# A change to a kernel

A Trainium2 kernel in Tile. Each change is traced through the code before it is run; then its result is given, and at the end why.

## The inputs

From the reference program:

~~~python
D_MODEL = 1024
BATCH = 1
SEQ = 1024
DEPTH = 1
CTX_LEN = 256
GRID_W = 64
ATTN_HEADS = 4
ATTN_HEAD_DIM = 64
ATTN_V_DIM = 2 * ATTN_HEAD_DIM
ATTN_QK_W = ATTN_HEADS * 2 * ATTN_HEAD_DIM
ATTN_V_W = ATTN_HEADS * ATTN_V_DIM
CONV_W = 512
CONV_K = 3
MIX_W = ATTN_V_W + CONV_W
PROJ_W = 2 * ATTN_QK_W + ATTN_V_W + 3 * CONV_W
Q_BLOCK = 128
ROPE_BASE = 10000.0
ROT_AXIS = ATTN_HEAD_DIM // 2
N_EXPERTS = 16
CAP_FACTOR = 2
D_EXPERT = 1024
EPS = 1e-6
kernel_name = "hybrid_diffattn_shortconv_ecmoe_dit"
_drawn_inputs = setup_inputs
def setup_inputs(seed: int = 0) -> dict:
    key = jax.random.key(seed)
    ks = jax.random.split(key, 24)
    f32 = jnp.float32
    nrm = lambda k, shape, s: jax.random.normal(k, shape, f32) * s
    gain = lambda k: 1.0 + 0.05 * jax.random.normal(k, (DEPTH, D_MODEL), f32)
    return {
        "x": nrm(ks[0], (BATCH, SEQ, D_MODEL), 1.0),
        "c": nrm(ks[1], (BATCH, D_MODEL), 1.0),
        "ctx": nrm(ks[2], (BATCH, CTX_LEN, D_MODEL), 1.0),
        "c_ctx": nrm(ks[3], (D_MODEL,), 1.0),
        "w_ada": nrm(ks[4], (DEPTH, D_MODEL, 6 * D_MODEL), 0.5 * D_MODEL ** -0.5),
        "b_ada": nrm(ks[5], (DEPTH, 6 * D_MODEL), 0.01),
        "norm_pre_mix": gain(ks[6]),
        "norm_post_mix": gain(ks[7]),
        "norm_pre_ffn": gain(ks[8]),
        "norm_post_ffn": gain(ks[9]),
        "w_in": nrm(ks[10], (DEPTH, D_MODEL, PROJ_W), D_MODEL ** -0.5),
        "conv_w": nrm(ks[11], (DEPTH, CONV_K, CONV_W), CONV_K ** -0.5),
        "lambda_q1": nrm(ks[12], (DEPTH, ATTN_HEAD_DIM), 0.1),
        "lambda_k1": nrm(ks[13], (DEPTH, ATTN_HEAD_DIM), 0.1),
        "lambda_q2": nrm(ks[14], (DEPTH, ATTN_HEAD_DIM), 0.1),
        "lambda_k2": nrm(ks[15], (DEPTH, ATTN_HEAD_DIM), 0.1),
        "subln_g": 1.0 + 0.05 * jax.random.normal(ks[16], (DEPTH, ATTN_V_DIM), f32),
        "w_out": nrm(ks[17], (DEPTH, MIX_W, D_MODEL), MIX_W ** -0.5),
        "w_router": nrm(ks[18], (DEPTH, D_MODEL, N_EXPERTS), D_MODEL ** -0.5),
        "w_gate": nrm(ks[19], (DEPTH, N_EXPERTS, D_MODEL, D_EXPERT), D_MODEL ** -0.5),
        "w_up": nrm(ks[20], (DEPTH, N_EXPERTS, D_MODEL, D_EXPERT), D_MODEL ** -0.5),
        "w_down": nrm(ks[21], (DEPTH, N_EXPERTS, D_EXPERT, D_MODEL), D_EXPERT ** -0.5),
    }
def setup_inputs(seed=0):
    import zlib
    import numpy as np
    out = dict(_drawn_inputs(seed))
    spreads = {}
    factors = {'norm_post_ffn': 3.813,
     'lambda_q1': 2.726,
     'lambda_q2': 8.0,
     'lambda_k2': 3.059,
     'subln_g': 3.413}
    for name, (base, spread) in spreads.items():
        noise = np.random.default_rng([zlib.crc32(name.encode()), seed]).standard_normal(out[name].shape)
        drawn = base * np.exp(spread * noise) if base else spread * noise
        out[name] = __import__('jax').numpy.asarray(drawn.astype(out[name].dtype))
    for name, factor in factors.items():
        out[name] = (out[name] * factor).astype(out[name].dtype)
    return out
~~~

## The kernel

This version passes the check below.

~~~python
import math
from contextlib import ExitStack
import numpy as np
import concourse.bass as bass
import concourse.tile as tile
from concourse import bacc, bass_isa, mybir
from concourse.bass_utils import run_bass_kernel_spmd
F32 = mybir.dt.float32
F32R = mybir.dt.float32r
BF = mybir.dt.bfloat16
I32 = mybir.dt.int32
AF = mybir.ActivationFunctionType
OP = mybir.AluOpType
AX = mybir.AxisListType
PSUM = bass.MemoryType.PSUM
DRAM = bass.MemoryType.DRAM
P = 128
D = 1024
T = 1024
NCTX = 256
NK = T + NCTX
H = 4
E = 16
CAP = 128
KT = 8
EPS = 1e-6
LAM_INIT = 0.8 - 0.6 * math.exp(-0.3 * 0)
SWAP = list(range(16, 32)) + list(range(16))
RAW = 6
KW = 4 * NK
NPA = 25
NPB = 14
NSP = 4
F0 = 24
FA = 6
FB = 4
def consts():
    f = np.float32
    inv = f(10000.0) ** (-np.arange(0, 32, 2, dtype=f) / f(32))
    t = np.arange(T)
    row = (t // 64).astype(f)
    col = (t % 64).astype(f)
    ar = row[:, None] * inv[None, :]
    ac = col[:, None] * inv[None, :]
    ang = np.concatenate([ar, ar, ac, ac], axis=-1).astype(np.float64)
    sign = np.where(np.arange(64) % 32 < 16, -1.0, 1.0)
    cos = np.tile(np.cos(ang).T, (2, 1)).astype(f)
    sin = np.tile((np.sin(ang) * sign).T, (2, 1)).astype(f)
    p = np.arange(P)
    import ml_dtypes
    bf = ml_dtypes.bfloat16
    tri = (p[:, None] < p[None, :]).astype(bf)
    tok = np.zeros((P, KT, 2), bf)
    tok[:, :, 0] = (np.arange(KT) * P)[None, :]
    tok[:, :, 1] = p[:, None]
    return {
        "rope": np.ascontiguousarray(np.stack([cos, sin], 1)),
        "ident": np.eye(P, dtype=f),
        "iota": np.tile(np.arange(P, dtype=f), (P, 1)),
        "tri": tri,
        "tok": tok,
    }
def prep(x, c, ctx, c_ctx, w_ada, b_ada, norm_pre_mix, norm_post_mix, norm_pre_ffn,
         norm_post_ffn, w_in, conv_w, lambda_q1, lambda_k1, lambda_q2, lambda_k2,
         subln_g, w_out, w_router, w_gate, w_up, w_down):
    a = np.asarray
    A = {}
    A["x"] = a(x)[0]
    A["ctx"] = a(ctx)[0]
    A["cv"] = np.stack([a(c)[0], a(c_ctx)]).reshape(2, KT, P).transpose(2, 1, 0)
    wa = a(w_ada)[0]
    A["wa1"] = wa[:, :2 * D].reshape(KT, P, 2 * D).transpose(1, 0, 2)
    A["wa2"] = wa[:, 2 * D:].reshape(KT, P, 4, D).transpose(2, 1, 0, 3)
    A["b2"] = np.tile(a(b_ada)[0, None, :2 * D], (2, 1))
    A["bF"] = a(b_ada)[0, :2 * D].reshape(2, KT, P).transpose(2, 1, 0)
    A["bR"] = a(b_ada)[0, 2 * D:].reshape(4, 1, D)
    A["npm"] = a(norm_pre_mix)[0].reshape(KT, P).T
    A["nrow"] = np.stack([a(norm_post_mix)[0], a(norm_pre_ffn)[0], a(norm_post_ffn)[0]]).reshape(3, 1, D)
    wi = a(w_in)[0]
    wb = wi.reshape(KT, P, 24, P).transpose(2, 1, 0, 3)
    A["wF"] = np.concatenate([wb[:8], wb[12:]], 0)
    A["wV"] = wi[:, 1024:1536].reshape(KT, P, 512).transpose(1, 0, 2)
    A["cw"] = a(conv_w)[0].reshape(3, 4, P).transpose(2, 1, 0)
    A["lam"] = np.concatenate([a(lambda_q1), a(lambda_q2), a(lambda_k1), a(lambda_k2)], 1)
    A["sg"] = a(subln_g)[0].reshape(P, 1)
    A["wO"] = a(w_out)[0].reshape(KT, P, D).transpose(1, 0, 2)
    A["wr"] = a(w_router)[0].reshape(KT, P, E).transpose(1, 0, 2)
    we = np.empty((E, 6, P, KT, 512), np.float32)
    g = a(w_gate)[0].reshape(E, KT, P, 2, 512).transpose(0, 3, 2, 1, 4)
    u = a(w_up)[0].reshape(E, KT, P, 2, 512).transpose(0, 3, 2, 1, 4)
    we[:, 0:4:2] = g
    we[:, 1:4:2] = u
    we[:, 4:6] = a(w_down)[0].reshape(E, 2, 4, P, D).transpose(0, 1, 3, 2, 4).reshape(E, 2, P, KT, 512)
    A["we"] = we
    A.update(consts())
    return {k: np.ascontiguousarray(v) for k, v in A.items()}
def build(tc, nc, I, out, dbg=None):
    V, S, G, PE, SY = nc.vector, nc.scalar, nc.gpsimd, nc.tensor, nc.sync
    dbg = dbg or {}
    EN = mybir.EngineType
    def f(ap):
        return ap.bitcast(F32)
    def split(hi, lo, src):
        S.activation(hi, src, AF.Copy)
        V.tensor_sub(lo, src, f(hi))
    def mm3(ps, wh, wl, mh, ml, first, last):
        PE.matmul(ps, wh, mh, start=first, stop=False)
        PE.matmul(ps, wh, ml, start=False, stop=False)
        PE.matmul(ps, wl, mh, start=False, stop=last)
    es = ExitStack()
    with es:
        es.enter_context(tc.manual_schedule(engines={EN.PE, EN.SP}))
        cp = es.enter_context(tc.tile_pool(name="cp", bufs=1))
        sm = es.enter_context(tc.tile_pool(name="sm", bufs=4))
        dr = es.enter_context(tc.tile_pool(name="dr", bufs=1, space=DRAM))
        pgA = es.enter_context(tc.tile_pool(name="pgA", bufs=NPA))
        psB = es.enter_context(tc.tile_pool(name="psB", bufs=3, space=PSUM))
        def pool(stack, name, bufs=1, **kw):
            return stack.enter_context(tc.tile_pool(name=name, bufs=bufs, reuse_waits="tile", **kw))
        def page(p, name, dt=F32, shape=(P, D)):
            return p.tile(list(shape), dt, name=name, tag="pg")
        def bank(shape, name):
            return psB.tile(list(shape), F32, name=name, tag="b")
        def rsqrt(ss, n, w=1):
            z = sm.tile([P, 5, w], F32, name=f"nz{w}")
            x, i, y, nh, t = (z[:, k, :] for k in range(5))
            i = i.bitcast(I32)
            V.tensor_scalar(x, ss, 1.0 / n, EPS, op0=OP.mult, op1=OP.add)
            V.tensor_scalar(i, x.bitcast(I32), 1, None, op0=OP.logical_shift_right)
            V.tensor_scalar(y.bitcast(I32), i, -1.0, float(0x5F3759DF), op0=OP.mult, op1=OP.add)
            V.tensor_scalar(nh, x, -0.5, None, op0=OP.mult)
            for _ in range(3):
                if w == 1:
                    V.scalar_tensor_tensor(t, y, nh[:, 0:1], y, op0=OP.mult, op1=OP.mult)
                else:
                    V.tensor_mul(t, y, y)
                    V.tensor_mul(t, t, nh)
                V.scalar_tensor_tensor(y, t, 1.5, y, op0=OP.add, op1=OP.mult)
            return y
        qS = [dr.tile([KT, P, 2, 2, P], F32, name=f"qS{h}") for h in range(H)]
        kS = [dr.tile([P, 2, NK], F32, name=f"kS{h}") for h in range(H)]
        vS = dr.tile([H, P, 2, 10, P], F32, name="vS")
        mS = dr.tile([KT, P, 2, KT, P], F32, name="mS")
        bS = dr.tile([4, 1, D], F32, name="bS")
        xnS = dr.tile([T, D], F32, name="xnS")
        ffS = dr.tile([T, D], F32, name="ffS")
        def const(n, shape, dt=F32, eng=SY):
            t = cp.tile(shape, dt, name=n)
            eng.dma_start(out=t, in_=I[n])
            return t
        cv = const("cv", [P, KT, 2])
        npm = const("npm", [P, KT])
        ident = const("ident", [P, P])
        ones = cp.tile([P, 1], F32, name="ones")
        V.memset(ones, 1.0)
        onesr = cp.tile([P, P], F32R, name="onesr")
        V.tensor_copy(out=onesr, in_=ones.to_broadcast([P, P]))
        onesb = cp.tile([P, P], BF, name="onesb")
        V.memset(onesb, 1.0)
        silu = cp.tile([P, KT, 2], F32, name="silu")
        sg_ = cp.tile([P, KT, 2], F32, name="sgm")
        S.activation(sg_, cv, AF.Exp, scale=-1.0)
        V.tensor_scalar(sg_, sg_, 1.0, None, op0=OP.add)
        V.reciprocal(sg_, sg_)
        V.tensor_mul(silu, cv, sg_)
        aF = cp.tile([P, KT, 2], F32, name="aF")
        shF = cp.tile([P, KT, 2], F32, name="shF")
        xh, xl = [], []
        eP = ExitStack()
        psA = pool(eP, "psA0", 5, space=PSUM)
        def acc(name="acc"):
            return psA.tile([P, 512], F32, name=name, tag="acc")
        e1 = ExitStack()
        xcp = pool(e1, "xcp")
        ch = [xcp.tile([P, NCTX], F32R, name=f"ch{k}") for k in range(KT)]
        cl = [xcp.tile([P, NCTX], F32R, name=f"cl{k}") for k in range(KT)]
        def wblock(cb):
            raw = page(pgA, "wraw", shape=(P, KT, P))
            SY.dma_start(out=raw, in_=I["wF"][cb])
            wh = page(pgA, "wh", F32R, (P, KT, P))
            wl = page(pgA, "wl", F32R, (P, KT, P))
            split(wh, wl, raw)
            return wh, wl
        e0 = ExitStack()
        wap = pool(e0, "wa", 3)
        xp = pool(e0, "xp")
        jp = pool(e0, "jp", 2)
        mrow = jp.tile([2, 2 * D], F32, name="mrow", bufs=1)
        SY.dma_start(out=mrow, in_=I["b2"])
        pm = [acc("pmod") for _ in range(4)]
        for kk in range(KT):
            w = wap.tile([P, 2 * D], F32, name="wa")
            SY.dma_start(out=w, in_=I["wa1"][:, kk, :])
            for q in range(4):
                PE.matmul(pm[q][0:2, :], silu[:, kk, :], w[:, q * 512:q * 512 + 512], start=(kk == 0),
                          stop=(kk == KT - 1))
        for q in range(4):
            sl = slice(q * 512, q * 512 + 512)
            V.tensor_add(mrow[:, sl], pm[q][0:2, :], mrow[:, sl])
        pmT = bank([P, 2, KT, 2], "pmT")
        for wh in range(2):
            for kt in range(KT):
                o = (wh * KT + kt) * P
                PE.transpose(out=pmT[:, wh, kt, :], in_=mrow[:, o:o + P], identity=ident[0:2, 0:2])
        V.tensor_copy(out=shF, in_=pmT[:, 0])
        V.scalar_tensor_tensor(aF, pmT[:, 1], 1.0, npm[:, :, None].to_broadcast([P, KT, 2]), op0=OP.add, op1=OP.mult)
        for kt in range(KT):
            xh.append(page(pgA, f"xh{kt}", F32R))
            xl.append(page(pgA, f"xl{kt}", F32R))
        xt = {}
        def load_x(grp):
            w = len(grp)
            ss = sm.tile([P, w], F32, name=f"ssx{w}")
            for j, i in enumerate(grp):
                xt[i] = xp.tile([P, D], F32, name=f"x{i}")
                src = I["x"][i * P:(i + 1) * P, :] if i < 8 else I["ctx"][(i - 8) * P:(i - 7) * P, :]
                SY.dma_start(out=xt[i], in_=src)
                junk = jp.tile([P, D], BF, name="junk")
                S.activation(junk, xt[i], AF.Square, accum_out=ss[:, j:j + 1])
            r = rsqrt(ss, D, w)
            for j, i in enumerate(grp):
                V.tensor_scalar(xt[i], xt[i], r[:, j:j + 1], None, op0=OP.mult)
        def xpose(i0, n, ci, hi, lo, kt):
            ps = bank([P, 512], "pT")
            for j in range(n):
                PE.transpose(out=ps[:, j * P:(j + 1) * P], in_=xt[i0 + j][:, kt * P:(kt + 1) * P], identity=ident)
            w = n * P
            full = jp.tile([P, 512], F32, name="full")
            S.activation(full[:, :w], ps[:, :w], AF.Identity, bias=shF[:, kt, ci:ci + 1], scale=aF[:, kt, ci:ci + 1])
            split(hi, lo, full[:, :w])
        def proj(ps, w, hf):
            sl = slice(hf * 512, hf * 512 + 512)
            for kt in range(KT):
                mm3(ps, w[0][:, kt, :], w[1][:, kt, :], xh[kt][:, sl], xl[kt][:, sl], kt == 0, kt == KT - 1)
        load_x((0, 1, 2, 3))
        wk = wblock(4)
        wq = wblock(0)
        load_x((4, 5, 6, 7))
        load_x((8, 9))
        for kt in range(KT):
            xpose(0, 4, 0, xh[kt][:, 0:512], xl[kt][:, 0:512], kt)
        a0 = [acc() for _ in range(5)]
        proj(a0[0], wk, 0)
        for kt in range(4):
            xpose(4, 4, 0, xh[kt][:, 512:1024], xl[kt][:, 512:1024], kt)
        proj(a0[2], wq, 0)
        for kt in range(4, 8):
            xpose(4, 4, 0, xh[kt][:, 512:1024], xl[kt][:, 512:1024], kt)
        proj(a0[1], wk, 1)
        for kt in range(KT):
            xpose(8, 2, 1, ch[kt], cl[kt], kt)
        proj(a0[3], wq, 1)
        for kt in range(KT):
            mm3(a0[4][:, :NCTX], wk[0][:, kt, :], wk[1][:, kt, :], ch[kt], cl[kt], kt == 0, kt == KT - 1)
        e0.close()
        ap = pool(e1, "a1", 2)
        cst = pool(e1, "ropec")
        vp = pool(e1, "wv", 9)
        acp = pool(e1, "acp")
        w5 = wblock(5)
        rope = cst.tile([P, 2, T], F32, name="rope")
        SY.dma_start(out=rope, in_=I["rope"])
        def put(src, hi, lo, scale=None):
            if scale is None:
                split(hi, lo, src)
            else:
                S.activation(hi, src, AF.Copy, scale=scale)
                V.scalar_tensor_tensor(lo, src, scale, f(hi), op0=OP.mult, op1=OP.subtract)
        def rot(ps, c0):
            t1 = ap.tile([P, 512], F32, name="t1")
            t2 = ap.tile([P, 512], F32, name="t2")
            V.tensor_mul(t1, ps, rope[:, 0, c0:c0 + 512])
            V.stream_shuffle(t2, ps, SWAP)
            V.tensor_mul(t2, t2, rope[:, 1, c0:c0 + 512])
            V.tensor_add(t1, t1, t2)
            return t1
        def hilo():
            return ap.tile([P, 512], F32R, name="hi"), ap.tile([P, 512], F32R, name="lo")
        def put_q(h, ps, c0):
            t1 = rot(ps, c0)
            hi, lo = hilo()
            put(t1, hi, lo, 0.125)
            t0 = c0 // P
            for m in range(2):
                a = slice(m * 64, m * 64 + 64)
                for r in range(2):
                    for j, x in enumerate((hi, lo)):
                        S.dma_start(out=qS[h][t0:t0 + 4, r * 64:r * 64 + 64, m, j, :].rearrange("t p e -> p t e"),
                                    in_=f(x[a, :]).rearrange("p (t e) -> p t e", e=P))
        def put_k(h, src, c0, n):
            hi, lo = hilo()
            put(src, hi[:, :n], lo[:, :n])
            for m in range(2):
                for j, x in enumerate((hi, lo)):
                    S.dma_start(out=kS[h][j * 64:j * 64 + 64, m, c0:c0 + n], in_=f(x[m * 64:m * 64 + 64, :n]))
        for hf in range(2):
            put_k(0, rot(a0[hf], hf * 512), NCTX + hf * 512, 512)
        put_k(0, a0[4][:, :NCTX], 0, NCTX)
        for hf in range(2):
            put_q(0, a0[2 + hf], hf * 512)
        bcw = {"G1": 0, "S2": None, "A2": 1, "G2": 2}
        def rows():
            for v, n in enumerate(("G1", "S2", "A2", "G2")):
                a = acp.tile([P, D], F32, name="rowacc")
                G.memset(a, 0.0)
                G.dma_start(out=a[0:1, :], in_=I["bR"][v])
                for k in range(KT):
                    w = acp.tile([P, D], F32, name="wa2", tag="w2", bufs=3)
                    G.dma_start(out=w, in_=I["wa2"][v, :, k, :])
                    V.scalar_tensor_tensor(a, w, silu[:, k, 0:1], a, op0=OP.mult, op1=OP.add)
                    yield
                row = acp.tile([P, D], F32, name="row")
                G.partition_all_reduce(row, a, P, bass_isa.ReduceOp.add)
                row = row[0:1, :]
                if n == "A2":
                    G.tensor_scalar(row, row, 1.0, None, op0=OP.add)
                if bcw[n] is not None:
                    nr = acp.tile([1, D], F32, name="nr", tag="w2", bufs=3)
                    G.dma_start(out=nr, in_=I["nrow"][bcw[n]])
                    G.tensor_mul(row, row, nr)
                G.dma_start(out=bS[v], in_=row)
        rowgen = rows()
        def block(cb, w=None):
            wh, wl = w or wblock(cb)
            for _ in range(3):
                next(rowgen, None)
            h = cb % 4
            for hf in range(2):
                ps = acc()
                c0 = hf * 512
                for kt in range(KT):
                    mm3(ps, wh[:, kt, :], wl[:, kt, :], xh[kt][:, c0:c0 + 512], xl[kt][:, c0:c0 + 512], kt == 0,
                        kt == KT - 1)
                if cb < 4:
                    put_q(h, ps, c0)
                else:
                    put_k(h, rot(ps, c0), NCTX + c0, 512)
            if cb >= 4:
                ps = acc()
                for kt in range(KT):
                    mm3(ps[:, :NCTX], wh[:, kt, :], wl[:, kt, :], ch[kt], cl[kt], kt == 0, kt == KT - 1)
                put_k(h, ps[:, :NCTX], 0, NCTX)
            for _ in range(3):
                next(rowgen, None)
        wvh, wvl = [], []
        for k in range(4):
            raw = vp.tile([P, 2, 512], F32, name="wvraw", tag="wv")
            SY.dma_start(out=raw, in_=I["wV"][:, 2 * k:2 * k + 2, :])
            a = vp.tile([P, 2, 512], F32R, name="wvh", tag="wv")
            b = vp.tile([P, 2, 512], F32R, name="wvl", tag="wv")
            split(a, b, raw)
            wvh += [a[:, 0, :], a[:, 1, :]]
            wvl += [b[:, 0, :], b[:, 1, :]]
        block(5, w5)
        late = {n: const(n, sh, dt, S) for n, sh, dt in (
            ("iota", [P, P], F32), ("tri", [P, P], BF), ("tok", [P, KT, 2], BF), ("cw", [P, 4, 3], F32),
            ("sg", [P, 1], F32), ("wr", [P, KT, E], F32))}
        lb = acp.tile([P, 256], F32, name="lb", tag="row")
        la = I["lam"]
        S.dma_start(out=lb, in_=bass.AP(tensor=la.tensor, offset=la.offset, ap=[[0, P], [1, 256]]))
        lp = acp.tile([P, 128], F32, name="lp", tag="w2", bufs=3)
        V.tensor_mul(lp, lb[:, 0:128], lb[:, 128:256])
        ls = cp.tile([P, 2], F32, name="ls")
        V.reduce_sum(ls, lp.rearrange("p (a b) -> p a b", a=2), axis=AX.X)
        S.activation(ls, ls, AF.Exp)
        neglam = cp.tile([P, 1], F32, name="neglam")
        V.tensor_sub(neglam, ls[:, 1:2], ls[:, 0:1])
        V.tensor_scalar(neglam, neglam, LAM_INIT, None, op0=OP.subtract)
        g08 = cp.tile([P, 1], F32, name="g08")
        V.tensor_scalar(g08, late["sg"], 1.0 - LAM_INIT, None, op0=OP.mult)
        for i in range(10):
            ps = acc()
            for kt in range(KT):
                mh, ml, c0 = (ch[kt], cl[kt], i * P) if i < 2 else (xh[kt], xl[kt], (i - 2) * P)
                mm3(ps, mh[:, c0:c0 + P], ml[:, c0:c0 + P], wvh[kt], wvl[kt], kt == 0, kt == KT - 1)
            hi, lo = hilo()
            split(hi, lo, ps)
            for j, t in enumerate((hi, lo)):
                S.dma_start(out=vS[:, :, j, i, :].rearrange("h p e -> p h e"),
                            in_=f(t).rearrange("p (h e) -> p h e", h=H))
            next(rowgen, None)
        for cb in (1, 6, 2, 7, 3):
            block(cb)
        for _ in rowgen:
            pass
        zero = acp.tile([P, D], F32, name="zero", tag="w2", bufs=3)
        G.memset(zero, 0.0)
        for t in range(KT):
            SY.dma_start(out=ffS[t * P:(t + 1) * P, :], in_=zero)
        e1.close()
        eP.close()
        e3 = ExitStack()
        ep = pool(e3, "ep")
        atp = pool(e3, "atp")
        op_ = pool(e3, "op", 2)
        stk = pool(e3, "stk", 2)
        vhp = pool(e3, "vhp", 2)
        qp_ = pool(e3, "qp", 3)
        cvp = pool(e3, "cvp")
        obp = pool(e3, "obp", 2)
        psS = pool(eP, "psS", 1, space=PSUM)
        def store(src, blk, c0):
            for o in range(0, src.shape[-1], 256):
                hi = op_.tile([P, 256], F32R, name="shi")
                lo = op_.tile([P, 256], F32R, name="slo")
                split(hi, lo, src[:, o:o + 256])
                t = (c0 + o) // P
                for j, x in enumerate((hi, lo)):
                    S.dma_start(out=mS[t:t + 2, :, j, blk, :].rearrange("t p e -> p t e"),
                                in_=f(x).rearrange("p (t e) -> p t e", t=2))
        def conv():
            for b in range(4):
                u = cvp.tile([P, T + 2], F32, name="u")
                V.memset(u[:, 0:1], 0.0)
                V.memset(u[:, T + 1:T + 2], 0.0)
                gc = page(pgA, "gc")
                for kind in range(3):
                    wh, wl = wblock((12, 16, 8)[kind] + b)
                    for hf in range(2):
                        c0 = hf * 512
                        sl = slice(c0, c0 + 512)
                        ps = bank([P, 512], "pf")
                        for kt in range(KT):
                            first, last = kt == 0, kt == KT - 1
                            PE.matmul(ps, wh[:, kt, :], xh[kt][:, sl], start=first, stop=False)
                            yield
                            PE.matmul(ps, wh[:, kt, :], xl[kt][:, sl], start=False, stop=False)
                            yield
                            PE.matmul(ps, wl[:, kt, :], xh[kt][:, sl], start=False, stop=last)
                            if not last:
                                yield
                        if kind == 0:
                            S.activation(gc[:, sl], ps, AF.Copy)
                        elif kind == 1:
                            V.tensor_mul(u[:, c0 + 1:c0 + 513], ps, gc[:, sl])
                            if hf == 1:
                                cw = late["cw"]
                                V.tensor_scalar(gc, u[:, 0:T], cw[:, b, 0:1], None, op0=OP.mult)
                                for k in (1, 2):
                                    V.scalar_tensor_tensor(gc, u[:, k:T + k], cw[:, b, k:k + 1], gc,
                                                           op0=OP.mult, op1=OP.add)
                        else:
                            V.tensor_mul(gc[:, sl], ps, gc[:, sl])
                            store(gc[:, sl], 4 + b, c0)
                        yield
        filler = conv()
        def fill(n):
            for _ in range(n):
                next(filler, None)
        def load_k(h):
            KK = stk.tile([P, 2, NK], F32R, name="KK")
            for m in range(2):
                G.dma_start(out=KK[:, m, :], in_=kS[h][:, m, :])
            return KK
        def load_q(h, qt):
            q = qp_.tile([P, 2, 2, P], F32R, name="q")
            G.dma_start(out=q, in_=qS[h][qt])
            return q
        def load_v(h):
            vv = vhp.tile([P, 2, 10, P], F32R, name="vv")
            G.dma_start(out=vv, in_=vS[h])
            return vv
        CH = (((0, 512), (512, 512), (1024, 256)), ((0, 256), (256, 512), (768, 512)))
        def scores(q, KK):
            ps = psS.tile([P, 2, NK], F32, name="ps")
            for m in range(2):
                for (k0, n) in CH[m]:
                    for j in range(2):
                        PE.matmul(ps[:, m, k0:k0 + n], q[:, m, j, :], KK[:, m, k0:k0 + n], start=(j == 0),
                                  stop=(j == 1))
            nm = sm.tile([P, 2], F32, name="nm")
            l = sm.tile([P, 2], F32, name="l")
            e0_ = ep.tile([P, NK], F32, name="e0", bufs=2)
            e1_ = ep.tile([P, NK], F32, name="e1")
            for m, e in enumerate((e0_, e1_)):
                V.tensor_reduce(out=nm[:, m:m + 1], in_=ps[:, m, :], axis=AX.X, op=OP.max, negate=True)
                S.activation(e, ps[:, m, :], AF.Exp, bias=nm[:, m:m + 1], accum_out=l[:, m:m + 1])
            r = sm.tile([P, 2], F32, name="r")
            V.reciprocal(r, l)
            s2 = sm.tile([P, 1], F32, name="s2")
            V.tensor_mul(s2, r[:, 1:2], neglam)
            S.activation(e0_, e0_, AF.Copy, scale=r[:, 0:1])
            V.scalar_tensor_tensor(e0_, e1_, s2[:, 0:1], e0_, op0=OP.mult, op1=OP.add)
            return e0_
        at = {}
        GRP = ((0, 4), (4, 4), (8, 2))
        def transp(e, qt, g):
            par = qt % 2
            k0, n = GRP[g]
            if par == 0:
                at[g] = (atp.tile([P, n, 2 * P], F32R, name=f"ath{g}"), atp.tile([P, n, 2 * P], F32R, name=f"atl{g}"))
            hi, lo = at[g]
            ps = bank([P, 4, P], "ptr")
            for j in range(n):
                PE.transpose(out=ps[:, j, :], in_=e[:, (k0 + j) * P:(k0 + j + 1) * P], identity=ident)
            sl = slice(par * P, par * P + P)
            split(hi[:, :, sl], lo[:, :, sl], ps[:, :n, :])
        def av(vv, h, qp):
            po = bank([P, 2 * P], "po")
            for g, (k0, n) in enumerate(GRP):
                hi, lo = at[g]
                for j in range(n):
                    k = k0 + j
                    mm3(po, vv[:, 0, k, :], vv[:, 1, k, :], hi[:, j, :], lo[:, j, :], k == 0, k == 9)
            if qp == 0 or h == H - 1:
                ob["o"] = obp.tile([P, T], F32, name="o")
                ob["ss"] = sm.tile([P, KT], F32, name="ss8")
                ob["q0"] = qp
            o, ss, q0 = ob["o"], ob["ss"], ob["q0"]
            c = 2 * (qp - q0)
            sl = slice(c * P, (c + 2) * P)
            sq = op_.tile([P, 2 * P], F32, name="sq")
            S.activation(o[:, sl], po, AF.Copy)
            S.activation(sq, po, AF.Square)
            last = qp == 3 or h == H - 1
            w = c + 2
            st = {}
            def norm1():
                px = bank([P, 2], "px")
                for j in range(2):
                    PE.matmul(px[:, j:j + 1], sq[:, j * P:j * P + P], ones[:, 0:1], start=True, stop=True)
                V.tensor_copy(out=ss[:, c:c + 2], in_=px)
                if last:
                    st["r"] = rsqrt(ss[:, 0:w], P, w)
            def norm2():
                for c0 in range(0, w, 4):
                    n = min(4, w - c0)
                    pr = bank([P, 4 * P], "pr")
                    for j in range(n):
                        PE.transpose(out=pr[:, j * P:j * P + P],
                                     in_=st["r"][:, c0 + j:c0 + j + 1].to_broadcast([P, P]), identity=ident)
                    s_ = slice(c0 * P, (c0 + n) * P)
                    V.scalar_tensor_tensor(o[:, s_], o[:, s_], g08[:, 0:1], pr[:, :n * P], op0=OP.mult, op1=OP.mult)
                    store(o[:, s_], h, (2 * q0 + c0) * P)
            return [norm1, norm2 if last else lambda: None]
        ob = {}
        seq = [(h, qt) for h in range(H) for qt in range(8)]
        KK = {0: load_k(0)}
        qq = [load_q(0, 0), load_q(0, 1)]
        VV = {0: load_v(0)}
        late_steps = []
        e_cur = scores(qq[0], KK[0])
        fill(F0)
        for i, (h, qt) in enumerate(seq):
            e = e_cur
            if i + 2 < len(seq):
                qq.append(load_q(*seq[i + 2]))
            if qt == 3 and h + 1 < H:
                KK[h + 1] = load_k(h + 1)
                VV[h + 1] = load_v(h + 1)
            if i + 1 < len(seq):
                e_cur = scores(qq[i + 1], KK[seq[i + 1][0]])
            steps = late_steps
            late_steps = []
            fill(FA)
            if steps:
                steps[0]()
            for g in range(3):
                transp(e, qt, g)
                fill(FB)
            if steps:
                steps[1]()
            if qt % 2:
                late_steps = av(VV[h], h, qt // 2)
        for s_ in late_steps:
            s_()
        for _ in filler:
            pass
        e3.close()
        eP.close()
        rp = pool(es, "rp")
        hp = pool(es, "hp", 9)
        e4 = ExitStack()
        pgB = pool(e4, "pgB", NPB)
        psO = pool(e4, "psO", 2, space=PSUM)
        woh, wol = [], []
        for kt in range(KT):
            raw = page(pgA, "woraw")
            SY.dma_start(out=raw, in_=I["wO"][:, kt, :])
            woh.append(page(pgA, "woh", F32R))
            wol.append(page(pgA, "wol", F32R))
            split(woh[-1], wol[-1], raw)
        bc = {}
        for v, n in enumerate(("G1", "S2", "A2", "G2")):
            bc[n] = page(hp if n == "G2" else pgB, "bc" + n)
            src = bS[v]
            SY.dma_start(out=bc[n], in_=bass.AP(tensor=src.tensor, offset=src.offset, ap=[[0, P], [1, D]]))
        hT = [None] * KT
        aff = rp.tile([P, KT, E], F32, name="aff")
        st = [dict() for _ in range(KT)]
        affT = page(pgB, "affT", shape=(E, T))
        def load_m(t):
            mm = [page(pgB, "mh", F32R, (P, KT, P)), page(pgB, "ml", F32R, (P, KT, P))]
            for j in range(2):
                G.dma_start(out=mm[j], in_=mS[t, :, j])
            xr = page(hp, "xr")
            SY.dma_start(out=xr, in_=I["x"][t * P:(t + 1) * P, :])
            st[t]["m"], st[t]["x"] = mm, xr
        def oproj(t, nh):
            if nh == 0:
                st[t]["ps"] = psO.tile([P, D], F32, name="po4")
            ps = st[t]["ps"]
            mh, ml = st[t]["m"]
            sl = slice(nh * 512, nh * 512 + 512)
            for kt in range(KT):
                mm3(ps[:, sl], mh[:, kt, :], ml[:, kt, :], woh[kt][:, sl], wol[kt][:, sl], kt == 0, kt == KT - 1)
        def post(t):
            ts = slice(t * P, t * P + P)
            ps = st[t]["ps"]
            m = page(pgB, "m4")
            ss = sm.tile([P, 1], F32, name="ss")
            S.activation(m, ps, AF.Square, accum_out=ss)
            r = rsqrt(ss, D)
            V.scalar_tensor_tensor(m, ps, r[:, 0:1], bc["G1"], op0=OP.mult, op1=OP.mult)
            hT[t] = st[t]["x"]
            V.tensor_add(hT[t], m, hT[t])
            ss = sm.tile([P, 1], F32, name="ss")
            S.activation(m, hT[t], AF.Square, accum_out=ss)
            r = rsqrt(ss, D)
            xn = page(pgB, "xn4")
            V.scalar_tensor_tensor(xn, hT[t], r[:, 0:1], bc["A2"], op0=OP.mult, op1=OP.mult)
            V.tensor_add(xn, xn, bc["S2"])
            S.dma_start(out=xnS[ts, :], in_=xn)
            if "xn" in dbg:
                S.dma_start(out=dbg["xn"][ts, :], in_=xn)
            st[t]["xn"] = xn
        def xtr(t):
            xT = page(pgB, "xT4", shape=(P, KT, P))
            for g in range(2):
                pp = bank([P, 4, P], "pt4")
                for j in range(4):
                    PE.transpose(out=pp[:, j, :], in_=st[t]["xn"][:, (4 * g + j) * P:(4 * g + j + 1) * P],
                                 identity=ident)
                S.activation(xT[:, 4 * g:4 * g + 4, :], pp, AF.Copy)
            st[t]["xT"] = xT
        def router(t):
            pl = bank([P, E], "pl")
            for kt in range(KT):
                PE.matmul(pl, st[t]["xT"][:, kt, :], late["wr"][:, kt, :], start=(kt == 0), stop=(kt == KT - 1))
            nm = sm.tile([P, 1], F32, name="rmx")
            V.tensor_reduce(out=nm, in_=pl, axis=AX.X, op=OP.max, negate=True)
            sx = sm.tile([P, 1], F32, name="rsx")
            ex = sm.tile([P, E], F32, name="rex")
            S.activation(ex, pl, AF.Exp, bias=nm[:, 0:1], accum_out=sx)
            V.reciprocal(sx, sx)
            V.tensor_scalar(aff[:, t, :], ex, sx[:, 0:1], None, op0=OP.mult)
        def afft(t):
            pq = bank([E, P], "pq")
            PE.transpose(out=pq, in_=aff[:, t, :], identity=ident)
            V.tensor_copy(out=affT[:, t * P:(t + 1) * P], in_=pq)
        load_m(0)
        load_m(1)
        for t in range(KT):
            oproj(t, 0)
            if t >= 2:
                router(t - 2)
            oproj(t, 1)
            post(t)
            if t + 2 < KT:
                load_m(t + 2)
            if t >= 1:
                xtr(t - 1)
            if t >= 2:
                afft(t - 2)
        router(KT - 2)
        afft(KT - 2)
        xtr(KT - 1)
        router(KT - 1)
        afft(KT - 1)
        if "aff" in dbg:
            S.dma_start(out=dbg["aff"].rearrange("(t p) e -> p t e", p=P), in_=aff)
        thr = rp.tile([P, E], F32, name="thr")
        pos = rp.tile([P, KT, E], F32, name="pos")
        tokb = rp.tile([P, KT, E, 5], BF, name="tokb")
        e5 = e4
        kp = pool(e5, "kp")
        m8 = kp.tile([E, 8], F32, name="m8")
        for r in range(CAP // 8):
            V.max(m8, affT)
            if r < CAP // 8 - 1:
                V.match_replace(out=affT, in_to_replace=m8, in_values=affT, imm_value=-1.0)
        pth = bank([P, E], "pth")
        PE.transpose(out=pth, in_=m8[:, 7:8].to_broadcast([E, P]), identity=ident[0:E, 0:E])
        V.tensor_copy(out=thr, in_=pth)
        thb = thr[:, None, :].to_broadcast([P, KT, E])
        ge = kp.tile([P, KT, 2, E], BF, name="ge")
        V.tensor_tensor(out=ge[:, :, 0, :], in0=aff, in1=thb, op=OP.is_gt)
        V.tensor_tensor(out=ge[:, :, 1, :], in0=aff, in1=thb, op=OP.is_equal)
        pp = bank([P, KT, 2 * E], "pp5")
        gf = ge.rearrange("p k a e -> p k (a e)")
        PE.matmul(pp, late["tri"], gf, start=True, stop=False)
        for j in range(KT - 1):
            n = KT - 1 - j
            PE.matmul(pp[:, j + 1:KT, :], onesb, gf[:, j:j + 1, :].to_broadcast([P, n, 2 * E]), start=False,
                      stop=(j == KT - 2))
        pn = bank([P, E], "pn5")
        for j in range(KT):
            PE.matmul(pn, onesb, ge[:, j, 0, :], start=(j == 0), stop=(j == KT - 1))
        ng = kp.tile([P, E], F32, name="ng")
        V.tensor_copy(out=ng, in_=pn)
        pc = kp.tile([P, KT, 2, E], F32, name="pc")
        V.tensor_copy(out=pc, in_=pp.rearrange("p k (a e) -> p k a e", a=2))
        BIG = 4096.0
        V.tensor_add(pc[:, :, 1, :], pc[:, :, 1, :], ng[:, None, :].to_broadcast([P, KT, E]))
        V.tensor_scalar(pc, pc, BIG, None, op0=OP.subtract)
        V.tensor_mul(pc, pc, ge)
        V.tensor_add(pos, pc[:, :, 0, :], pc[:, :, 1, :])
        V.tensor_scalar(pos, pos, BIG, None, op0=OP.add)
        V.tensor_copy(out=tokb[:, :, :, 0:2], in_=late["tok"][:, :, None, :].to_broadcast([P, KT, E, 2]))
        rest = kp.tile([P, KT, E], F32, name="rest")
        V.tensor_copy(out=tokb[:, :, :, 2], in_=aff)
        V.tensor_sub(rest, aff, tokb[:, :, :, 2])
        V.tensor_copy(out=tokb[:, :, :, 3], in_=rest)
        V.tensor_sub(rest, rest, tokb[:, :, :, 3])
        V.tensor_copy(out=tokb[:, :, :, 4], in_=rest)
        e5.close()
        e6 = ExitStack()
        x1 = pool(e6, "x1")
        spl = pool(e6, "spl", NSP)
        psE = pool(e6, "psE", 5, space=PSUM)
        def eacc(name):
            return psE.tile([P, 512], F32, name=name, tag="acc")
        def route(e):
            oh = x1.tile([P, KT, P], BF, name="oh")
            for j in range(KT):
                V.tensor_scalar(oh[:, j, :], late["iota"], pos[:, j, e:e + 1], None, op0=OP.is_equal)
            pi = bank([P, 5], "pi")
            for j in range(KT):
                PE.matmul(pi, oh[:, j, :], tokb[:, j, e, :], start=(j == 0), stop=(j == KT - 1))
            s = sm.tile([P, 5], F32, name="slot")
            V.tensor_copy(out=s, in_=pi)
            idx = sm.tile([P, 1], I32, name="idx")
            V.tensor_add(idx, s[:, 0:1], s[:, 1:2])
            g = sm.tile([P, 1], F32, name="g")
            V.tensor_add(g, s[:, 2:3], s[:, 3:4])
            V.tensor_add(g, g, s[:, 4:5])
            xs = x1.tile([P, D], F32, name="xs")
            G.indirect_dma_start(out=xs, out_offset=None, in_=xnS[:, :],
                                 in_offset=bass.IndirectOffsetOnAxis(ap=idx[:, :1], axis=0))
            return idx, g, xs, s
        def tsplit(src, k0, hi, lo):
            pp = bank([P, 4, P], "ptt")
            for j in range(4):
                PE.transpose(out=pp[:, j, :], in_=src[:, j * P:(j + 1) * P], identity=ident)
            split(hi[:, k0:k0 + 4, :], lo[:, k0:k0 + 4, :], pp)
        def chunk(e, c):
            r = []
            for q in range(4):
                raw = page(pgA, "raw", shape=(P, 2, 512))
                SY.dma_start(out=raw, in_=I["we"][e, c, :, 2 * q:2 * q + 2, :])
                hi = spl.tile([P, 2, 512], F32R, name="whi")
                lo = spl.tile([P, 2, 512], F32R, name="wlo")
                split(hi, lo, raw)
                r.append((hi, lo))
            return r
        def prod(ps, xh_, xl_, w):
            for kt in range(KT):
                hi, lo = w[kt // 2]
                mm3(ps, xh_[:, kt, :], xl_[:, kt, :], hi[:, kt % 2, :], lo[:, kt % 2, :], kt == 0, kt == KT - 1)
        def xsplit(xs):
            hi, lo = x1.tile([P, KT, P], F32R, name="xsh"), x1.tile([P, KT, P], F32R, name="xsl")
            for k in range(2):
                tsplit(xs[:, k * 512:k * 512 + 512], 4 * k, hi, lo)
            return hi, lo
        def glu(hg, hu):
            a = x1.tile([P, 512], F32, name="act", bufs=2)
            S.activation(a, hg, AF.Silu)
            V.tensor_mul(a, a, hu)
            return a
        cur = route(0)
        xh_, xl_ = xsplit(cur[2])
        for e in range(E):
            idx, g = cur[:2]
            ach, acl = x1.tile([P, KT, P], F32R, name="ach"), x1.tile([P, KT, P], F32R, name="acl")
            acts = []
            for fh in range(2):
                hg = eacc("hg")
                prod(hg, xh_, xl_, chunk(e, 2 * fh))
                if fh:
                    tsplit(acts[0], 0, ach, acl)
                elif e + 1 < E:
                    nxt = route(e + 1)
                hu = eacc("hu")
                prod(hu, xh_, xl_, chunk(e, 2 * fh + 1))
                acts.append(glu(hg, hu))
            if e + 1 < E:
                xh_, xl_ = xsplit(nxt[2])
            pys = [eacc("pyy") for _ in range(2)]
            for c in range(2):
                if c:
                    tsplit(acts[1], 4, ach, acl)
                w = chunk(e, 4 + c)
                for j in range(4):
                    hi, lo = w[j]
                    kt = 4 * c + j
                    for dh in range(2):
                        mm3(pys[dh], ach[:, kt, :], acl[:, kt, :], hi[:, dh, :], lo[:, dh, :], kt == 0, kt == KT - 1)
            if e + 1 < E:
                y = x1.tile([P, D], F32, name="y")
                for dh in range(2):
                    S.activation(y[:, dh * 512:dh * 512 + 512], pys[dh], AF.Copy, scale=g[:, 0:1])
                G.indirect_dma_start(out=ffS[:, :], out_offset=bass.IndirectOffsetOnAxis(ap=idx[:, :1], axis=0),
                                     in_=y, in_offset=None, compute_op=OP.add)
                cur = nxt
        fh_, fl_ = [], []
        for t in range(KT):
            raw = page(pgA, "ffr")
            SY.dma_start(out=raw, in_=ffS[t * P:(t + 1) * P, :])
            fh_.append(page(pgA, "ffh", F32R))
            fl_.append(page(pgA, "ffl", F32R))
            split(fh_[-1], fl_[-1], raw)
        identr = page(pgA, "identr", F32R, (P, P))
        V.tensor_copy(out=identr, in_=ident)
        yh, yl = page(pgA, "yh", F32R), page(pgA, "yl", F32R)
        for dh in range(2):
            sl = slice(dh * 512, dh * 512 + 512)
            S.activation(yh[:, sl], pys[dh], AF.Copy, scale=g[:, 0:1])
            V.scalar_tensor_tensor(yl[:, sl], pys[dh], g[:, 0:1], f(yh[:, sl]), op0=OP.mult, op1=OP.subtract)
        s = cur[3]
        oht = page(pgA, "oht", F32R, (P, KT, P))
        tt = sm.tile([P, KT], F32, name="tt")
        for t in range(KT):
            V.tensor_scalar(tt[:, t:t + 1], s[:, 0:1], s[:, 1:2], float(-t * P), op0=OP.add, op1=OP.add)
            V.tensor_scalar(oht[:, t, :], late["iota"], tt[:, t:t + 1], None, op0=OP.is_equal)
        e6.close()
        e7 = ExitStack()
        psF = pool(e7, "psF", 2, space=PSUM)
        for t in range(KT):
            ps = psF.tile([P, D], F32, name="pff")
            for dh in range(2):
                sl = slice(dh * 512, dh * 512 + 512)
                PE.matmul(ps[:, sl], identr, fh_[t][:, sl], start=True, stop=False)
                PE.matmul(ps[:, sl], identr, fl_[t][:, sl], start=False, stop=False)
                PE.matmul(ps[:, sl], oht[:, t, :], yh[:, sl], start=False, stop=False)
                PE.matmul(ps[:, sl], oht[:, t, :], yl[:, sl], start=False, stop=True)
            o = page(pgA, "o7")
            ss = sm.tile([P, 1], F32, name="ss")
            S.activation(o, ps, AF.Square, accum_out=ss)
            r = rsqrt(ss, D)
            V.scalar_tensor_tensor(o, ps, r[:, 0:1], bc["G2"], op0=OP.mult, op1=OP.mult)
            (G if t % 2 == 0 else V).tensor_add(o, o, hT[t])
            S.dma_start(out=out[t * P:(t + 1) * P, :], in_=o)
        e7.close()
def kernel(**inputs):
    A = prep(**inputs)
    nc = bacc.Bacc("TRN2", target_bir_lowering=False, num_devices=1)
    I = {k: nc.dram_tensor("in_" + k, v.shape, mybir.dt.from_np(v.dtype), kind="ExternalInput").ap()
         for k, v in A.items()}
    out = nc.dram_tensor("out_y", (T, D), F32, kind="ExternalOutput").ap()
    with tile.TileContext(nc) as tc:
        build(tc, nc, I, out)
    r = run_bass_kernel_spmd(nc, [{"in_" + k: v for k, v in A.items()}], core_ids=[0])
    return r.results[0]["out_y"].reshape(1, T, D)
~~~

## The check

Each version is built for the chip and then run in the instruction-level simulator with its race detector on. The run must end, and the outputs must be finite and agree with the reference within bounds. A version can fail by a data race, a semaphore race, a deadlock, NaN or inf, wrong values, a read of memory that it has not written, or a refusal by the build. The simulator fills memory that was never written with NaN and refuses most reads of bytes that still belong to an earlier tile. Tile gives a tile its slot at its first write; tiles of one tag take their slots in the order in which the code first writes them, while other ready work may be reordered; a deadlock over slots is found when the kernel is built.

## Change 1, to the kernel above

~~~diff
--- before.py
+++ after.py
@@ -28,11 +28,13 @@
 SWAP = list(range(16, 32)) + list(range(16))
 RAW = 6
 KW = 4 * NK
-NPA = 25
+NPA = 22
 NPB = 14
 NSP = 4
-F0 = 24
-FA = 6
+SKEW = 2
+F00 = 24
+F0 = 20
+FA = 5
 FB = 4
 def consts():
     f = np.float32
@@ -298,32 +300,8 @@
         put_k(0, a0[4][:, :NCTX], 0, NCTX)
         for hf in range(2):
             put_q(0, a0[2 + hf], hf * 512)
-        bcw = {"G1": 0, "S2": None, "A2": 1, "G2": 2}
-        def rows():
-            for v, n in enumerate(("G1", "S2", "A2", "G2")):
-                a = acp.tile([P, D], F32, name="rowacc")
-                G.memset(a, 0.0)
-                G.dma_start(out=a[0:1, :], in_=I["bR"][v])
-                for k in range(KT):
-                    w = acp.tile([P, D], F32, name="wa2", tag="w2", bufs=3)
-                    G.dma_start(out=w, in_=I["wa2"][v, :, k, :])
-                    V.scalar_tensor_tensor(a, w, silu[:, k, 0:1], a, op0=OP.mult, op1=OP.add)
-                    yield
-                row = acp.tile([P, D], F32, name="row")
-                G.partition_all_reduce(row, a, P, bass_isa.ReduceOp.add)
-                row = row[0:1, :]
-                if n == "A2":
-                    G.tensor_scalar(row, row, 1.0, None, op0=OP.add)
-                if bcw[n] is not None:
-                    nr = acp.tile([1, D], F32, name="nr", tag="w2", bufs=3)
-                    G.dma_start(out=nr, in_=I["nrow"][bcw[n]])
-                    G.tensor_mul(row, row, nr)
-                G.dma_start(out=bS[v], in_=row)
-        rowgen = rows()
         def block(cb, w=None):
             wh, wl = w or wblock(cb)
-            for _ in range(3):
-                next(rowgen, None)
             h = cb % 4
             for hf in range(2):
                 ps = acc()
@@ -340,8 +318,6 @@
                 for kt in range(KT):
                     mm3(ps[:, :NCTX], wh[:, kt, :], wl[:, kt, :], ch[kt], cl[kt], kt == 0, kt == KT - 1)
                 put_k(h, ps[:, :NCTX], 0, NCTX)
-            for _ in range(3):
-                next(rowgen, None)
         wvh, wvl = [], []
         for k in range(4):
             raw = vp.tile([P, 2, 512], F32, name="wvraw", tag="wv")
@@ -378,11 +354,8 @@
             for j, t in enumerate((hi, lo)):
                 S.dma_start(out=vS[:, :, j, i, :].rearrange("h p e -> p h e"),
                             in_=f(t).rearrange("p (h e) -> p h e", h=H))
-            next(rowgen, None)
         for cb in (1, 6, 2, 7, 3):
             block(cb)
-        for _ in rowgen:
-            pass
         zero = acp.tile([P, D], F32, name="zero", tag="w2", bufs=3)
         G.memset(zero, 0.0)
         for t in range(KT):
@@ -394,10 +367,11 @@
         atp = pool(e3, "atp")
         op_ = pool(e3, "op", 2)
         stk = pool(e3, "stk", 2)
-        vhp = pool(e3, "vhp", 2)
+        vhp = pool(e3, "vhp")
         qp_ = pool(e3, "qp", 3)
         cvp = pool(e3, "cvp")
-        obp = pool(e3, "obp", 2)
+        obp = pool(e3, "obp")
+        rwp = pool(e3, "rwp", 2)
         psS = pool(eP, "psS", 1, space=PSUM)
         def store(src, blk, c0):
             for o in range(0, src.shape[-1], 256):
@@ -443,6 +417,28 @@
                             V.tensor_mul(gc[:, sl], ps, gc[:, sl])
                             store(gc[:, sl], 4 + b, c0)
                         yield
+        bcw = {"G1": 0, "S2": None, "A2": 1, "G2": 2}
+        def rows():
+            for v, n in enumerate(("G1", "S2", "A2", "G2")):
+                a = rwp.tile([P, D], F32, name="rowacc", bufs=1)
+                G.memset(a, 0.0)
+                G.dma_start(out=a[0:1, :], in_=I["bR"][v])
+                for k in range(KT):
+                    w = rwp.tile([P, D], F32, name="wa2", tag="w2")
+                    SY.dma_start(out=w, in_=I["wa2"][v, :, k, :])
+                    V.scalar_tensor_tensor(a, w, silu[:, k, 0:1], a, op0=OP.mult, op1=OP.add)
+                    yield
+                row = rwp.tile([P, D], F32, name="row", tag="w2")
+                G.partition_all_reduce(row, a, P, bass_isa.ReduceOp.add)
+                row = row[0:1, :]
+                if n == "A2":
+                    G.tensor_scalar(row, row, 1.0, None, op0=OP.add)
+                if bcw[n] is not None:
+                    nr = rwp.tile([1, D], F32, name="nr", tag="w2")
+                    G.dma_start(out=nr, in_=I["nrow"][bcw[n]])
+                    G.tensor_mul(row, row, nr)
+                G.dma_start(out=bS[v], in_=row)
+        rowgen = rows()
         filler = conv()
         def fill(n):
             for _ in range(n):
@@ -470,18 +466,20 @@
                                   stop=(j == 1))
             nm = sm.tile([P, 2], F32, name="nm")
             l = sm.tile([P, 2], F32, name="l")
-            e0_ = ep.tile([P, NK], F32, name="e0", bufs=2)
-            e1_ = ep.tile([P, NK], F32, name="e1")
+            e0_ = ep.tile([P, NK], F32, name="e0", bufs=SKEW + 1)
+            e1_ = ep.tile([P, NK], F32, name="e1", bufs=2)
             for m, e in enumerate((e0_, e1_)):
                 V.tensor_reduce(out=nm[:, m:m + 1], in_=ps[:, m, :], axis=AX.X, op=OP.max, negate=True)
                 S.activation(e, ps[:, m, :], AF.Exp, bias=nm[:, m:m + 1], accum_out=l[:, m:m + 1])
             r = sm.tile([P, 2], F32, name="r")
             V.reciprocal(r, l)
             s2 = sm.tile([P, 1], F32, name="s2")
-            V.tensor_mul(s2, r[:, 1:2], neglam)
-            S.activation(e0_, e0_, AF.Copy, scale=r[:, 0:1])
-            V.scalar_tensor_tensor(e0_, e1_, s2[:, 0:1], e0_, op0=OP.mult, op1=OP.add)
-            return e0_
+            V.tensor_scalar(s2, r[:, 1:2], l[:, 0:1], neglam[:, 0:1], op0=OP.mult, op1=OP.mult)
+            S.activation(e1_, e1_, AF.Copy, scale=s2[:, 0:1])
+            G.tensor_add(e0_, e0_, e1_)
+            dg = ep.tile([P, P], F32, name="dg", bufs=SKEW + 1)
+            V.tensor_scalar(dg, ident, r[:, 0:1], None, op0=OP.mult)
+            return e0_, dg
         at = {}
         GRP = ((0, 4), (4, 4), (8, 2))
         def transp(e, qt, g):
@@ -492,7 +490,7 @@
             hi, lo = at[g]
             ps = bank([P, 4, P], "ptr")
             for j in range(n):
-                PE.transpose(out=ps[:, j, :], in_=e[:, (k0 + j) * P:(k0 + j + 1) * P], identity=ident)
+                PE.matmul(ps[:, j, :], e[0][:, (k0 + j) * P:(k0 + j + 1) * P], e[1], start=True, stop=True)
             sl = slice(par * P, par * P + P)
             split(hi[:, :, sl], lo[:, :, sl], ps[:, :n, :])
         def av(vv, h, qp):
@@ -503,7 +501,7 @@
                     k = k0 + j
                     mm3(po, vv[:, 0, k, :], vv[:, 1, k, :], hi[:, j, :], lo[:, j, :], k == 0, k == 9)
             if qp == 0 or h == H - 1:
-                ob["o"] = obp.tile([P, T], F32, name="o")
+                ob["o"] = obp.tile([P, 2 * P], F32, name="o2", bufs=2) if h == H - 1 else obp.tile([P, T], F32, name="o")
                 ob["ss"] = sm.tile([P, KT], F32, name="ss8")
                 ob["q0"] = qp
             o, ss, q0 = ob["o"], ob["ss"], ob["q0"]
@@ -539,29 +537,36 @@
         qq = [load_q(0, 0), load_q(0, 1)]
         VV = {0: load_v(0)}
         late_steps = []
-        e_cur = scores(qq[0], KK[0])
-        fill(F0)
-        for i, (h, qt) in enumerate(seq):
-            e = e_cur
+        es_ = []
+        def issue(i):
+            h, qt = seq[i]
+            es_.append(scores(qq[i], KK[h]))
             if i + 2 < len(seq):
                 qq.append(load_q(*seq[i + 2]))
-            if qt == 3 and h + 1 < H:
+            if qt == 4 and h + 1 < H:
                 KK[h + 1] = load_k(h + 1)
-                VV[h + 1] = load_v(h + 1)
-            if i + 1 < len(seq):
-                e_cur = scores(qq[i + 1], KK[seq[i + 1][0]])
+        fill(F00)
+        for i in range(SKEW):
+            issue(i)
+            fill(F0)
+        for i, (h, qt) in enumerate(seq):
+            if i + SKEW < len(seq):
+                issue(i + SKEW)
             steps = late_steps
             late_steps = []
             fill(FA)
             if steps:
                 steps[0]()
             for g in range(3):
-                transp(e, qt, g)
+                transp(es_[i], qt, g)
                 fill(FB)
             if steps:
                 steps[1]()
             if qt % 2:
                 late_steps = av(VV[h], h, qt // 2)
+                if qt == 7 and h + 1 < H:
+                    VV[h + 1] = load_v(h + 1)
+            next(rowgen, None)
         for s_ in late_steps:
             s_()
         for _ in filler:
~~~

### Trace

1. The hunks in order.
 - Constants: `NPA` 25 to 22 (tag `pg` in `pgA`); `SKEW = 2` and `F00 = 24` are new; `F0` becomes 20 and `FA` becomes 5.
 - `rows()` and `rowgen` leave the projection phase. Two sets of three `next` calls leave `block`, one leaves the V loop, and the drain `for _ in rowgen: pass` goes.
 - `vhp` and `obp` go to one buffer; `rwp` is new with two.
 - `rows()` returns after `conv`, using `rwp`, with `wa2` loads on `SY`.
 - `scores`: `e0` gets 3 slots, `e1` 2, `dg` 3. Normalization by `r[:,0]` moves into a diagonal matrix.
 - `transp`: a matmul against `dg` replaces the transpose.
 - `av`: the last head uses `o2` of 256 columns, two slots.
 - Main loop: scores run two steps ahead, the K load moves to `qt == 4`, the V load follows the last `av` of a head, and there is one `next(rowgen, None)` per step.

2. Do 22 pages suffice? Projection first writes are raw, wh, wl for `wk`, the same for `wq`, then 16 xh/xl: 6 + 16 = 22. Both raws die after their splits. `w5` needs three slots: two come from those raws and one from its own raw or from `wk`, whose last use `a0[4]` stands earlier on PE. Conv holds 16 + wh + wl + gc = 19, leaving three for the next block. The final phase holds 16 + `identr`, `yh`, `yl`, `oht` = 20, leaving two for `o7`. No cycle is found.

3. Does the attention phase fit in SBUF? Bytes per partition:
 - `ep` 15360 + 10240 + 1536 = 27136
 - `atp` 20480
 - `op` 6144
 - `stk` 20480
 - `vhp` 10240
 - `qp` 6144
 - `cvp` 4128 padded
 - `obp` 4096 + 2048 = 6144
 - `rwp` 4096 + 8192 = 12288
 These total 113184. `pgA` adds 90112, giving 203296. `cp` comes to about 3168 and `sm` to about 3456 (864 bytes of padded tags, four slots each), giving 209920. The Trainium skill's SBUF page leaves about 208 KiB, so about 2,900 bytes remain. The same sum for the old code is 210432, so the new total is lower.

4. Is the softmax algebra kept? `s2 = r1 * l0 * neglam`, then `e1 *= s2` and `e0 += e1`. The matmul gives out[k,q] = e0[q,k] * r0[q] through `dg`. The result is e0*r0 + e1*r1*l0*r0*neglam, and l0*r0 = 1. This equals the old expression. Both pointer scalars of `V.tensor_scalar(s2, ...)` are fp32, as one shared dtype requires. `G.tensor_add` touches only SBUF. In `transp` every matmul has `start=True, stop=True` on its own 128 columns. Each clears the bank's bits but not its data, and nothing accumulates there, so this closes.

5. Is any score slot reused too soon? At i = 0, scores 0 and 1 exist and `issue(2)` takes the third `e0` and `dg` slot. At i = 1, `issue(3)` needs slot 0, last read by `transp(es_[0], ...)`, which is earlier on PE. At i = 29, `issue(31)` is the last issue; 30 and 31 issue none. `e1` is dead after the add, so two slots turn over.

6. Are q, K and V present when named? `issue(0)` appends q2 and `issue(1)` appends q3, so `qq[i]` always exists. Three `qp` slots hold i, i+1 and i+2. `KK[1]` is loaded at `issue(4)` and first used at `issue(8)`. Its second slot is free, and later ones follow the previous head's scores. `VV[1]` is written after `av(VV[0], 0, 3)` at i = 7; its next reader is i = 9. One slot suffices because the reads of head 0 are already emitted before the load.

7. Does one `o` slot hold? For heads 0 to 2, `o` is last used by `norm2` at the next head's qt 0, and the new `o` is written at qt 1. For head 3, `c = 0` always, so the slice is 0:256, exactly the width of `o2`. Two `o2` slots cover the late step. It closes.

8. Can the `SY` load of `wa2` block SP in a ring? SP keeps program order. The third `wa2` waits for the first multiply on V, which needs `a` and `silu` only. At a row boundary the order in tag `w2` is wa2 k6, k7, `row`, `nr`, next wa2. `row` needs `a` complete, and the next load waits for `row` and `nr`, both worked by G alone. `rowacc` with one slot is rewritten after `partition_all_reduce`. No edge goes back to a later SP load.

9. Who writes each row of `bS`, and how often is `rowgen` advanced? `rows()` yields once per (v, k): 4 × 8 = 32 yields. The reduction and `G.dma_start(out=bS[v], in_=row)` stand after the inner loop, so they run on the call that follows the yield at k = 7.
 - Call 1 stops at (0,0); call 8 stops at (0,7).
 - Call 9 writes `bS[0]` and stops at (1,0).
 - Call 17 writes `bS[1]`; call 25 writes `bS[2]` and stops at (3,0).
 - Call 32 stops at (3,7).
 - `bS[3]` would be written on call 33.

10. Is there a call 33? `seq` has 4 × 8 = 32 entries, and `next(rowgen, None)` stands once in that loop body. `fill` advances only `filler`. The old calls in `block` and the V loop are removed, as is the old drain. After the loop come `for s_ in late_steps`, `for _ in filler: pass` and `e3.close()`; the last hunk adds nothing there. The generator stays suspended, and the G2 tail is never emitted.

11. Who reads `bS[3]`? The output-projection setup loops over `("G1", "S2", "A2", "G2")` and loads `bc["G2"]` from `bS[3]` across 128 partitions. The allocation of the tile `bS` does not stop the build. Row 3 has no writer, and its DRAM bytes carry the simulator's NaN fill. The load reads that NaN for `bc["G2"]`, by which `V.scalar_tensor_tensor(o, ps, r[:, 0:1], bc["G2"], ...)` multiplies every output row. Rows 0 to 2 are sound, so router and experts are unaffected.

12. Weighing. Pages, space, algebra, slots and queue order close. The one fault is certain on every schedule: 32 advances for a generator whose last write needs a 33rd. Its cause is a read of DRAM never written. Its visible form is NaN, first in the copied gain row and then in the whole output, since the fill shows such bytes as NaN rather than refusing them. NaN is the forecast, with the unwritten read (G) as the other name for the same event.

Verdict before the run: it produces NaN or inf (chance of passing: 3 in 100).

### Result

The version produced NaN or inf.

~~~text
NonfiniteError: bS_81 has 131072 nan elements, 100%
~~~

## Trying a fix

Steps 9 to 11 found this fault. The message names `bS_81`; its 131072 NaN elements are the 128 × 1024 broadcast read of `bS[3]`, 100% unwritten. The repair must supply call 33 before `e3.close()`, while `rwp` is open.

~~~diff
--- before.py
+++ after.py
@@ -572,4 +572,6 @@
         for _ in filler:
             pass
+        for _ in rowgen:
+            pass
         e3.close()
         eP.close()
~~~

The drain makes call 33, which reduces row 3, multiplies by its gain and writes `bS[3]` before the code loads `bc["G2"]`. It adds no `SY` load, and its `row` and `nr` take the two `w2` slots after `wa2` k6 and k7, whose only reader is V. No space is added. A wrong value that the NaN hid in the changed softmax or final pages remains possible, but the trace gives no sign of one. Chance of passing: 93 in 100.

The patched version passed the check.

The pass confirms the repair: the 33rd call is made and row 3 is written before its reader. The patch cures the fault, keeps the whole change and adds no order beyond what the tail's own instructions, slots and reader need. It emits the G2 tail after the attention loop; a drain right behind that loop, before `late_steps`, should serve too. No wrong value stood behind the NaN. The patched version was not run on a chip.

## Why change 1 failed

The deciding rule is in the code: a generator's tail needs one more resumption than its yields. The check supplies the rest, that the simulator fills memory that was never written with NaN. Before the change, six `block` calls made 6 × 6 advances and the V loop 10, 46 in all, so the tail ran even before the drain, a second guard.

A chip would be harmed too (not run): `bc["G2"]` would hold whatever those DRAM bytes contained, and it multiplies every output row.

The trace in hindsight. The forecast was right, by the real cause. Steps 9 and 10 decided it.

Step 2 is false in "one from its own raw": `split` reads raw to write `wl`, so raw still holds its page when `wl` needs one. The third page comes from the finished `wk` or `wq`. The count of 22 stands.

Step 8 is false in "which needs `a` and `silu` only": the multiply also reads `w`, whose own load stands earlier on SP. Its order in tag `w2` is also not that of every row, since S2 has no `nr`. Neither makes a ring, so the closure stands.

Step 12 is false in "NaN, first in the copied gain row": the message names the source, `bS_81`.

The byte totals, 209920 and 210432, recount correctly. The result settles NaN against a refused read. The patched version keeps the page count, the skew, the single buffers and the q loads on `G`, so its pass supports those closures.

To carry over. When a generator that interleaves work is moved to a new loop, count its resumptions: code after the last yield needs one call more than there are yields, so check that a drain or enough calls still stand before the first reader of what that tail writes, and while the pools it uses are open.
